# A change to a kernel

A Trainium2 kernel in raw Bass. Each change is traced through the code before it is run; then its result is given, and at the end why.

## The inputs

From the reference program:

~~~python
D_MODEL = 1024
BATCH = 1
SEQ = 256
DEPTH = 1
MEM_LEN = 256
D_CONV = D_MODEL
CONV_KERNEL = 31
D_SHORT = D_MODEL
SHORT_KERNEL = 3
D_POOL = D_MODEL
POOL_WINDOWS = (2, 4, 8, 16)
N_POOL_GROUPS = 4
POOL_GROUP = D_POOL // N_POOL_GROUPS
N_BRANCHES = 3
D_IN_PROJ = 2 * D_CONV + 3 * D_SHORT + D_POOL + N_BRANCHES * D_MODEL
N_XHEADS = 4
XHEAD_DIM = D_MODEL // N_XHEADS
N_EXPERTS = 32
TOP_K = 4
D_EXPERT = D_MODEL
SWIGLU_LIMIT = 7.0
SWIGLU_ALPHA = 1.702
EXPERT_BLOCK = 128
DEEPNORM_ALPHA = float((2 * DEPTH) ** 0.25)
DEEPNORM_BETA = float((8 * DEPTH) ** -0.25)
LN_EPS = 1e-5
DEPTH_2 = 2
HEAD_DIM = 64
N_SB_HEADS = 8
N_MOBA_HEADS = 8
N_ATT_HEADS = N_SB_HEADS + N_MOBA_HEADS
ATT_W = N_ATT_HEADS * HEAD_DIM
SB_QBLOCK = 128
MOBA_BLOCK = 256
MOBA_TOPK = 3
MOBA_QBLOCK = 32
N_RET_HEADS = 4
RET_DK = D_MODEL // N_RET_HEADS
RET_DV = 2 * RET_DK
RET_QK_W = N_RET_HEADS * RET_DK
RET_V_W = N_RET_HEADS * RET_DV
RET_CHUNK = 128
D_FF = -(-8 * D_MODEL // 768) * 256
def setup_inputs(seed=0):
    out = dict(first_inputs(seed))
    for name, value in second_inputs(seed + 1).items():
        if name != "x":
            out[name + "_2"] = value
    return out
def setup_inputs(seed=0):
    import zlib
    import numpy as np
    out = dict(_drawn_inputs(seed))
    spreads = {}
    factors = {'mem_ln_g': 4.962,
     'mem_ln_b': 2.891,
     'ln_a_b': 4.214,
     'b_a_out': 3.791,
     'b_gu': 8.0,
     'b_down': 8.0,
     'ret_gn_2': 2.883}
    for name, (base, spread) in spreads.items():
        noise = np.random.default_rng([zlib.crc32(name.encode()), seed]).standard_normal(out[name].shape)
        drawn = base * np.exp(spread * noise) if base else spread * noise
        out[name] = __import__('jax').numpy.asarray(drawn.astype(out[name].dtype))
    for name, factor in factors.items():
        out[name] = (out[name] * factor).astype(out[name].dtype)
    return out
~~~

## The kernel

This version passes the check below. Parts that the changes do not touch are left out, as marked.

~~~python
from contextlib import ExitStack
import concourse.bass as bass
import numpy as np
from concourse import mybir
F32 = mybir.dt.float32
F32R = mybir.dt.float32r
I32 = mybir.dt.int32
U32 = mybir.dt.uint32
ALU = mybir.AluOpType
ACT = mybir.ActivationFunctionType
AX_X = mybir.AxisListType.X
P = 128
D = 1024
T = 256
DC = D // P
TT = T // P
COLS = 512
RING = 4
HIGHS = 3
ERING = 6
HALF = COLS // 2
BANKS = 4
TAPS_A, TAPS_B = 31, 3
WINDOWS = (2, 4, 8, 16)
BAND = 2 * P + WINDOWS[-1]
# ... lines 26 to 32 stand in the diff
LN_EPS, RMS_EPS, GN_EPS = 1e-5, 1e-6, 1e-5
NEG = -1e30
FF = 2816
FC = FF // P
BIAS_ROUND = 1
ADA_SETS = (range(0, 12), range(12, 16), range(16, 24))
# ... lines 39 to 44 stand in the diff
PARAMS = [("b_in", 72), ("conv_a_w", TAPS_A * DC), ("conv_b_w", TAPS_B * DC), ("mem_ln_g", DC), ("mem_ln_b", DC),
          ("conv_a_b", DC), ("ln_a_g", DC), ("ln_a_b", DC), ("b_a_out", DC), ("pool_scale", DC), ("ln1_g", DC),
          ("ln1_b", DC), ("ln2_g", DC), ("ln2_b", DC), ("c_2", DC),
          ("norm_gains_2", 4 * DC), ("ret_gn_2", 16), ("ada_b_2", 96), ("b_gu", NEXP * 16)]
# ... lines 49 to 53 left out
CONST1 = [("ident", P), ("later", P), ("before", P), ("slot", P), ("band", len(WINDOWS) * BAND), ("router_b", NEXP)]
CONST2 = [("ret_cos", T), ("ret_sin", T), ("rope_cos", T), ("rope_sin", T), ("swap", P), ("strict", P), ("causal", P)]
C1, NC1, C2, NC2 = {}, 0, {}, 0
# ... lines 57 to 73 left out
class Plan:
    def __init__(self):
        self.tiles = []
        self.units = []
        self.groups = 0
        self.products = 0
        self.done = {}
# ... lines 81 to 87 left out
        t.slot = (t.n + self.shift) % RING
# ... lines 89 to 94 left out
    def block(self, parts, rows=D, token=False, before_last=None, by_half=False):
# ... lines 96 to 99 left out
        b.units = []
        for k0 in range(0, rows, D):
            k1 = min(k0 + D, rows)
            cut, at = [], 0
# ... lines 104 to 136 left out
def build_program(nc, a, consts1, consts2, decay, params, rows, out):
    with ExitStack() as ctx:
# ... lines 139 to 141 left out
        def sem(name):
            if name not in sems:
                sems[name] = ctx.enter_context(nc.semaphore(name))
            return sems[name]
# ... lines 146 to 149 left out
        ring = [sb(f"ring{i}", [P, DC, COLS]) for i in range(ERING)]
        slot_bytes = DC * COLS * 4
        ring_at = nc.sbuf_base - ERING * slot_bytes
        def alias(name, shape, offset):
            return nc.alloc_sbuf_tensor_at(name, shape, F32R, offset=offset)
# ... lines 155 to 161 stand in the diff
        arena = sb("arena", [P, 9 * DC * T])
        arena_at = nc.sbuf_base - 9 * DC * T * 4
        arena_r = alias("arena_r", [P, 9 * DC * T], arena_at)
        a_pad = sb("a_pad", [P, DC, T + TAPS_A - 1])
        cv_pad = sb("cv_pad", [P, DC, T + TAPS_B - 1])
# ... lines 167 to 173 left out
        silu_c = sb("silu_c", [P, 32 * DC + ADA_WIDTH - 1])
# ... lines 175 to 177 left out
        ada_acc = c1[:, C1["band"]:C1["band"] + 512]
        def big(i):
            return arena[:, i * DC * T:(i + 1) * DC * T].rearrange("p (c t) -> p c t", c=DC)
# ... lines 181 to 183 left out
        def pc(name, i=0, n=1):
            return par[:, PCOL[name] + i:PCOL[name] + i + n]
# ... lines 186 to 201 left out
        qT, attn = big(2), big(5)
        plan = Plan()
        w_in = a["w_in"][0]
        O_SIG, O_GB, O_GC, O_V, O_POOL, O_G = D, 2 * D, 3 * D, 4 * D, 5 * D, 6 * D
# ... lines 206 to 208 left out
        gb = [plan.block([(w_in, O_GB + 512 * i, 512)]) for i in range(2)]
        ada = []
        def products_of(n):
# ... lines 212 to 218 stand in the diff
                t = plan.tile([(a["ada_w_2"][i // 12][:, (i % 12) * 512:(i % 12) * 512 + 512], 0, DC)])
                if i in SUMMED:
                    t.freed = [("early_sum", DC * (SUMMED.index(i) + 1))]
                elif i < ADA_SETS[2].start:
                    t.freed = [("ada_product", products_of(i + 1))]
                else:
                    t.freed = [("ada_sum", DC * (i - ADA_SETS[2].start + 1))]
                ada.append(t)
# ... lines 227 to 238 left out
        pool_tile.freed = [("mm_done", plan.products)]
# ... lines 240 to 272 left out
        xo = []
# ... lines 274 to 280 left out
        N1, PRODUCTS1, UNITS1 = len(plan.tiles), plan.products, len(plan.units)
# ... lines 282 to 324 left out
        rk = [plan.block([(ret_w, D + 512 * i, 512)]) for i in range(2)]
        rv = [plan.block([(ret_w, 2 * D + 512 * i, 512)], token=True) for i in range(4)]
        rg, ret_turn = [], []
        for i in range(RH):
            rg.append(plan.block([(ret_w, 4 * D + 512 * i, 512)]))
            ret_turn.append(plan_products(2))
        ro = [plan.block([(a["ret_w_o_2"][0], 512 * i, 512)], rows=2 * D, token=True, by_half=i == 1) for i in range(2)]
        plan_feed_forward(1)
        plan.stop()
        loaded = [sem(f"loaded{i}") for i in range(RING)]
# ... lines 335 to 360 stand in the diff
        def is_steady(e, part):
            return places[e, part][0] == steady[part] and taken(e, part) - places[e, part][2] == 6
# ... lines 363 to 369 stand in the diff
            if isinstance(e, int):
                b, n = places[e, part][0:2]
                return b, n + behind[b]
            return steady[part], e
        last_slots = first_slots[0:2]
        def at(t):
            return ring[t.slot]
        def ahead(g):
            u = plan.unit_of[g]
            return min([u + HIGHS - 1] + [stop for stop in plan.stops if stop >= u])
        def raw_part(u):
            if u.token:
                return at(u.tile)[:, u.k_in:u.k_in + u.kc, :]
            return at(u.tile)[:, 0:u.kc, u.j * HALF:(u.j + 1) * HALF]
        def low_part(u):
            if u.token:
# ... lines 386 to 392 stand in the diff
        def wait_evac(eng, g):
            eng.wait_ge(evac[g % BANKS], g // BANKS + 1)
        def wait_evac_all(eng, blocks):
# ... lines 396 to 410 left out
        actT = cut(e0 + 3584, 512).rearrange("p (c j) -> p c j", c=DC)
        last_actT = cut(e0, 512).rearrange("p (c j) -> p c j", c=DC)
        y_s, GT = cut(e0 + 4096, 512), cut(e0 + 4608, 256)
# ... lines 414 to 424 stand in the diff
        top8 = beside_cut(320, 16).rearrange("p (i e) -> p i e", i=2)
        idxf = beside_cut(336, 16).rearrange("p (i e) -> p i e", i=2)
        negm, den, rden, cmax, over = (beside_cut(352 + 2 * k, 2) for k in range(5))
        MAXIT = T // CAP * NEXP
# ... lines 429 to 431 left out
        c2 = a_pad[:, :, :].rearrange("p c t -> p (c t)")
        soft_t = [c2[:, NC2:NC2 + 768].rearrange("p (h n) -> p h n", h=2),
                  cv_pad[:, :, :].rearrange("p c t -> p (c t)")[:, RH * T:RH * T + 768].rearrange("p (h n) -> p h n", h=2)]
        inner = [t[:, j, :] for t in soft_t for j in range(2)]
        dec = cv_pad[:, :, :].rearrange("p c t -> p (c t)")[:, 0:RH * T].rearrange("p (h t) -> p h t", h=RH)
# ... lines 437 to 459 left out
        rot_t = [cut(DC * T + 1024 * i, 1024).rearrange("p (h t) -> p h t", h=RH) for i in range(2)]
        gn_stats = rstd[:, 0:48].rearrange("p (h i s) -> p h i s", h=RH, i=TT)
        gn_moments = rstd[:, 48:64].rearrange("p (h i m) -> p h i m", h=RH, i=TT)
        gn_inv, gn_shift = (rstd[:, 64 + 8 * k:72 + 8 * k].rearrange("p (h i) -> p h i", h=RH) for k in range(2))
        ada_bank = (bank[7], bank[ada_group % BANKS], bank[6])
        beside = spare[:, :, :].rearrange("p j n -> p (j n)")
# ... lines 466 to 473 stand in the diff
            return ada_bank[s][:, 0:4 * n].rearrange("p (q i) -> p q i", q=4)
        def mod_cols(s):
            i = ADA_SETS[s]
            return [t[:, 4 * i.start:4 * i.stop].rearrange("p (i q) -> p q i", q=4) for t in (mod[:, :], pc("ada_b_2", 0, 96))]
        rows_1, rows_2, rows_3 = (arena[:, k * DC * T:(k + 1) * DC * T] for k in (6, 4, 8))
        row_end = cut(17408, D)
        gate_row, gate_diag = beside[:, 2 * D:3 * D], beside[:, 3 * D:4 * D]
        gated = [cut(DC * T + 512 * i, 512) for i in range(2)]
        junk, sums = cut(DC * T + 1024, D), small[:, 0:4]
# ... lines 483 to 490 left out
        def split(name, src, high, low, turned=False):
# ... lines 492 to 506 left out
        s_attn = split("attn", attn, split_big(2), split_big(5))
# ... lines 508 to 543 left out
        def _(sp):
            first, first_col, _ = plan.tiles[0].parts[0]
            for b in steady:
                if behind[b]:
                    sp.sem_inc(held_loaded[b], 16 * behind[b])
# ... lines 549 to 554 left out
            def load_tile(t):
# ... lines 556 to 558 left out
                for w, at_col, kc in t.parts[0 if t.n else 1:]:
                    if w is None:
                        sp.dma_start(ring[t.slot][:, :, 0:256],
                                     a["pool_w"][0].rearrange("g (k p) n -> p (g k) n", p=P)).then_inc(loaded[t.slot], 16)
                    else:
                        sp.dma_start(ring[t.slot][:, 0:kc, at_col:at_col + w.shape[1]],
                                     w.rearrange("(k p) n -> p k n", p=P)).then_inc(loaded[t.slot], 16)
            def gu_rows(e, k):
                return a["w_gu"][0][e, 2 * P * k:2 * P * (k + 1), :].rearrange("(p k) n -> p k n", p=P)
            def down_rows(e, k):
                return a["w_down"][0][e, 4 * P * k:4 * P * (k + 1), :].rearrange("(p k) n -> p k n", p=P)
            def expert_tile(e, part, b, row=None):
                if part < RING:
                    sp.dma_start(gu_held[b], gu_rows(e if row is None else row, part)).then_inc(held_loaded[b], 16)
                else:
                    sp.dma_start(down_held[b], down_rows(e if row is None else row, part - RING)).then_inc(
                        held_loaded[b], 16)
            first_home = {places[e, part][0]: (e, part) for _, e, part in reversed(first_tiles)
                          if places[e, part][2] is None}
# ... lines 578 to 583 stand in the diff
                load_tile(t)
            sp.dma_start(mem_tok, a["mem"].rearrange("(i p) f -> p i f", p=P)).then_inc(sem("mem_in"), 16)
            sp.dma_start(x_tok, a["x"].rearrange("(i p) f -> p i f", p=P)).then_inc(sem("x_tok_in"), 16)
            sp.dma_start(c1[:, :], consts1).then_inc(sem("c1_in"), 16)
            def lent_tile(i):
                if LENT.index(i):
                    sp.wait_ge(sem("early_sum"), DC * SUMMED.index(i))
# ... lines 591 to 604 stand in the diff
                if t.n == branch_out["a", 0].units[0].tile.n:
# ... lines 606 to 632 stand in the diff
                    sp.wait_ge(sem("tiles_taken"), before + 1)
                    expert_tile(e, part, b)
            sp.wait_ge(sem("rounds_ready"), 1)
            rest = sp.value_load(nrounds[0:1, 1:2], min_val=NEXP - 2, max_val=T // CAP * NEXP - 2)
            with sp.Fori(rounds_out, rest) as e:
                for part in range(RING):
                    sp.wait_ge(sem("tiles_taken"), taken(e + 2, part) - 5)
                    expert_tile(e + 2, part, steady[part], (e + 2) % NEXP)
                for part in (RING, RING + 1):
                    sp.wait_ge(sem("tiles_taken"), taken(e + 1, part) - 5)
                    expert_tile(e + 1, part, steady[part], (e + 1) % NEXP)
            for k, slot in enumerate(last_slots):
                sp.wait_ge(sem("tiles_taken"), taken(rest + 1, k) + 1)
                part = 4 - 2 * k
                sp.dma_start(down_held[slot][:, 0:part, :],
                             down_rows(NEXP - 1, k)[:, 0:part, :]).then_inc(held_loaded[slot], 16)
            sp.dma_start(down_held[last_slots[1]][:, 2:4, :], down_rows(NEXP - 1, 1)[:, 2:4, :]).then_inc(sem("last_rows"), 16)
            sp.wait_ge(sem("m_gather"), rest + 2)
            sp.dma_start(rows_3, rows[:, 4 * D:6 * D]).then_inc(sem("rows_in"), 16)
            for t in plan.tiles[N1:]:
# ... lines 653 to 658 stand in the diff
                load_tile(t)
            for i in range(TT):
                for o in range(2):
# ... lines 662 to 666 left out
        def _(pe):
# ... lines 668 to 671 left out
            def arrived(t):
                pe.wait_ge(loaded[t.slot], t.loaded)
            def split_ready(name):
                first, pieces = splits[name][0:2]
                pe.wait_ge(sem("x_split"), first + pieces - pieces // 2 + pieces // 4)
            def feature(b, x, units=(0, 1, 2, 3, 4, 5), turned=None):
                for u in [b.units[i] for i in units if i < len(b.units)]:
# ... lines 679 to 681 left out
                    high, low = high_part(u), low_part(u)
                    if turned and u is b.units[0]:
# ... lines 684 to 694 left out
                        for k in range(u.kc):
                            if k % 4 == 0:
                                pe.wait_ge(sem("x_split"), first + 3 + k // 4)
# ... lines 698 to 700 left out
                        mm.then_inc(sem("mm_done"), 1)
                        continue
                    for ch in range(2):
                        for k in range(u.kc):
# ... lines 705 to 707 left out
                            if ch == 0 and u.j == 0 and kk == b.kc // 2 and x[2]:
                                pe.wait_ge(sem("x_split"), x[2])
                            for n, (w, xs) in enumerate(((high, x[0]), (high, x[1]), (low, x[0]))):
                                mm = pe.matmul(acc_bank[:, ch * T:(ch + 1) * T], w[:, k, ch * P:(ch + 1) * P],
                                               xs[:, kk, :], start=kk + ch + n == 0, stop=kk == b.kc - 1 and n == 2,
                                               skip_group_check=True)
                    mm.then_inc(sem("mm_done"), 1)
            def token(b, x, ready=None, units=(0, 1, 2, 3, 4, 5)):
# ... lines 716 to 719 left out
                for u, i in steps:
                    g = b.groups[i]
                    high, low = high_part(u), low_part(u)
# ... lines 723 to 725 left out
                    for k in range(u.kc):
                        kk = u.k0 + k
                        if i == 0 and kk == b.kc // 2 and x[2]:
                            pe.wait_ge(sem("x_split"), x[2])
# ... lines 730 to 735 left out
                    mm.then_inc(sem("mm_done"), 1)
            def turn(t, between=None):
                for i in range(TT):
                    if i and between:
                        between()
                    pe.wait_ge(sem("tok_ready"), TT * t.n + i + 1)
                    for h in range(2):
# ... lines 743 to 750 left out
                        mm.then_inc(sem("mm_done"), 1)
# ... lines 752 to 763 left out
                        pe.wait_ge(sem("ln_sq"), 2 * n.n - 1 + c // (DC // 2))
                    mm = pe.matmul(bank[5][:, 0:T], n.mean[:, :], n.sq[:, c, :], start=c == 0, stop=c == DC - 1)
                mm.then_inc(sem("ln_var"), 1)
# ... lines 767 to 776 stand in the diff
            def early_rows(h):
                pe.wait_ge(sem("ones_at"), 1)
                pe.wait_ge(sem("early_sum"), DC * (SUMMED.index(SUM_ROWS[h][-1]) + 1))
                for q, i in enumerate(SUM_ROWS[h]):
                    mm = pe.matmul(ada_bank[0][32 * q:32 * q + 32, :], ones_at[:, ADA_SUMS - 1 - i:ADA_SUMS - 1 - i + 32],
                                   early_sums[SUMMED.index(i)], start=False, stop=False, skip_group_check=True)
                mm.then_inc(sem("early_row"), 1)
            def ada_rows(h):
# ... lines 785 to 787 left out
                for q in range(4):
                    at_col = ADA_SUMS - 1 - (4 * h + q)
# ... lines 790 to 806 left out
            for k, g in enumerate(pool_groups):
# ... lines 808 to 812 left out
                mm.then_inc(sem("mm_done"), 1)
            def pool_windows(i):
                for k in (2 * i, 2 * i + 1):
# ... lines 816 to 825 left out
                    mm.then_inc(sem("mm_done"), 1)
# ... lines 827 to 833 left out
            pe.wait_ge(sem("silu_c"), 1)
# ... lines 835 to 844 left out
            pe.wait_ge(sem("conv_step"), TAPS_A * DC)
# ... lines 846 to 878 left out
            def x_out(h):
# ... lines 880 to 885 left out
                mm.then_inc(sem("x_out"), 1)
# ... lines 887 to 908 left out
            pe.wait_ge(sem("router_in"), 32)
# ... lines 910 to 918 left out
            pe.matmul(bank[2][:, 0:NEXP], ones[:, :], mask[:, 1, :], start=False, stop=True).then_inc(sem("r_totals"), 1)
# ... lines 920 to 931 left out
                    pairs_of = xg_s[:, 2 * P * (c // 2):2 * P * (c // 2 + 1)].rearrange("p (m j) -> p j m", j=2)
                    mm = pe.transpose(bank[6][:, c * P:(c + 1) * P], pairs_of[:, c % 2, :], ident)
                mm.then_inc(sem("m_xturn"), 1)
# ... lines 935 to 947 stand in the diff
                for b in range(2):
                    pe.wait_ge(sem("m_gus"), it * 2 + (b + 1))
# ... lines 950 to 953 left out
            def turn_gates(e, dst=bank[5]):
                pe.wait_ge(sem("m_gsel"), e + 1)
                for i in range(TT):
                    mm = pe.transpose(dst[:, i * P:(i + 1) * P], Gsel[i], ident)
                mm.then_inc(sem("m_gturn"), 1)
# ... lines 959 to 971 stand in the diff
                pe.wait_ge(sem("m_act"), e * 2 + (1 + t))
                for j in range(4):
                    if j == 0:
                        pe.wait_ge(held_loaded[s], (loads_in + 1) * 16)
# ... lines 976 to 988 left out
            def scatter(e, begun=False, stop=True):
# ... lines 990 to 994 left out
                for q in range(4):
# ... lines 996 to 998 left out
                    pe.matmul(bank[4 + q][:, :], GT[o:o + 64, i * P:(i + 1) * P], y_s[o:o + 64, :],
                              start=not (begun or biased), stop=stop, skip_group_check=begun).then_inc(sem("m_scatter"), 1)
# ... lines 1001 to 1027 left out
            rest = pe.value_load(nrounds[0:1, 1:2], min_val=NEXP - 2, max_val=T // CAP * NEXP - 2)
# ... lines 1029 to 1038 left out
            pe.wait_ge(sem("m_xgT"), rest + 2)
            expert_gate_up(rest + 1, (0, 1))
            pe.wait_ge(sem("m_acc"), rest * 4 + 4)
# ... lines 1042 to 1044 left out
            pe.wait_ge(sem("m_gus"), rest * 2 + 4)
# ... lines 1046 to 1147 left out
            pe.wait_ge(sem("c2_in"), 32)
# ... lines 1149 to 1223 left out
            def ret_turned(h):
                pe.wait_ge(sem("gn_x"), h + 1)
                for q, g in enumerate(ret_turn[h]):
# ... lines 1227 to 1231 left out
                    mm.then_inc(sem("mm_done"), 1)
# ... lines 1233 to 1258 left out
        def _(act):
# ... lines 1260 to 1265 left out
            def high_until(n):
                while highs[0] <= n:
                    u = plan.units[highs[0]]
                    act.wait_ge(loaded[u.tile.slot], u.tile.loaded)
                    if u.n >= HIGHS:
                        act.wait_ge(sem("mm_done"), plan.units[u.n - HIGHS].done)
                    nc.scalar.activation(high_part(u), raw_part(u), ACT.Copy).then_inc(sem("w_high"), 1)
                    highs[0] += 1
            def split_high(name, turned=None, which=None):
                first, pieces, src, high, _ = splits[name]
                if first:
                    act.wait_ge(sem("x_split"), first)
                for k in which or range(pieces):
                    if turned:
                        wait_evac(act, turned.groups[k])
                    nc.scalar.activation(piece(high, k, pieces), piece(src, k, pieces), ACT.Copy).then_inc(sem("x_high"), 1)
            def complete(g):
                if g in plan.unit_of:
                    high_until(ahead(g))
                act.wait_ge(sem("mm_done"), plan.done[g])
# ... lines 1286 to 1318 left out
            def turn_out(t, i):
                g, parts = turned_part(t, i, 0)
                act.wait_ge(sem("mm_done"), plan.done[g])
# ... lines 1322 to 1331 left out
            def turn_out_last(t, name):
                g, parts = turned_part(t, 1, 0)
                act.wait_ge(sem("mm_done"), plan.done[g])
# ... lines 1335 to 1371 left out
            def norm_std(n):
# ... lines 1373 to 1375 left out
                nc.scalar.activation(rstd[:, :], bank[5][:, 0:T], ACT.Sqrt, scale=1.0 / D, bias=n.eps).then_inc(sem("ln_std"), 1)
            def ada_take(s):
                if s == 2:
                    act.wait_ge(sem("ada_row"), ADA_SUMS // 4)
                else:
                    act.wait_ge(sem("ada_product"), products_of(ADA_SETS[s].stop))
                if s == 0:
                    act.wait_ge(sem("early_row"), len(SUM_ROWS))
                if s:
                    act.wait_ge(sem("ada_reduced"), s)
                nc.scalar.activation(ada_acc, ada_bank[s][:, :], ACT.Copy).then_inc(sem("ada_taken"), 1)
# ... lines 1387 to 1389 left out
            for k in range(2):
# ... lines 1391 to 1393 left out
                nc.scalar.activation(high_part(first)[:, 4 * k:4 * k + 4, :], raw_part(first)[:, 4 * k:4 * k + 4, :],
                                     ACT.Copy).then_inc(sem("w_high" if k else "first_high"), 1)
# ... lines 1396 to 1399 left out
            nc.scalar.activation(silu_c[:, ADA_WIDTH - 1::32], pc("c_2", 0, DC), ACT.Silu).then_inc(sem("silu_c"), 1)
# ... lines 1401 to 1448 left out
            act.wait_ge(sem("mm_done"), plan.done[turn_mem.groups[3]])
# ... lines 1450 to 1495 left out
            def x_in(h):
                act.wait_ge(sem("x_out"), h + 1)
# ... lines 1498 to 1510 left out
            act.wait_ge(sem("x_oT"), XHEADS // 2)
# ... lines 1512 to 1515 left out
            act.wait_ge(sem("x_oT"), XHEADS)
# ... lines 1517 to 1535 left out
            def halves_in(it):
                act.wait_ge(sem("tiles_taken"), taken(it, RING - 1) + 1)
# ... lines 1538 to 1548 left out
            def outputs_in(e, src=bank[7]):
                act.wait_ge(sem("tiles_taken"), taken(e, RING + 1) + 1)
# ... lines 1551 to 1555 left out
            nc.scalar.activation(gateT[0:NEXP, :], bank[5][0:NEXP, 0:T], ACT.Copy).then_inc(sem("r_gateT_in"), 1)
# ... lines 1557 to 1561 left out
            rest = act.value_load(nrounds[0:1, 1:2], min_val=NEXP - 2, max_val=T // CAP * NEXP - 2)
# ... lines 1563 to 1574 left out
            act.wait_ge(sem("m_scatter"), rest * 4 + 4)
            gates_in(rest + 1, bank[1])
            act.wait_ge(sem("tiles_taken"), taken(rest, RING + 1) + 3)
# ... lines 1578 to 1745 left out
        def _(dve):
# ... lines 1747 to 1753 left out
            def low_until(n):
                while lows[0] <= n:
                    u = plan.units[lows[0]]
                    dve.wait_ge(sem("w_high"), u.n + 1)
                    V.tensor_tensor(low_part(u), raw_part(u), high_part(u).bitcast(F32), ALU.subtract).then_inc(sem("w_low"), 1)
                    lows[0] += 1
            def split_low(name, which=None):
                first, pieces, src, high, low = splits[name]
                for k in which or range(pieces):
                    dve.wait_ge(sem("x_high"), first + k + 1)
                    V.tensor_tensor(piece(low, k, pieces), piece(src, k, pieces), piece(high, k, pieces).bitcast(F32),
                                    ALU.subtract).then_inc(sem("x_split"), 1)
# ... lines 1766 to 1789 left out
            def conv_until(n):
                while taps[0] < n:
                    m = taps[0]
                    pair, tap, c = m // (2 * TAPS_A), m % (2 * TAPS_A) // 2, 2 * (m // (2 * TAPS_A)) + m % 2
                    if tap == 0:
                        wait_evac(dve, glu[pair].groups[1])
                        V.tensor_scalar(conv[:, c, :], a_pad[:, c, 0:T], pc("conv_a_w", c), pc("conv_a_b", c), ALU.mult,
                                        ALU.add).then_inc(sem("conv_step"), 1)
                    else:
                        dve.wait_ge(sem("conv_step"), m - 1)
                        V.scalar_tensor_tensor(out=conv[:, c, :], in0=a_pad[:, c, tap:tap + T],
                                               scalar=pc("conv_a_w", tap * DC + c), in1=conv[:, c, :], op0=ALU.mult,
                                               op1=ALU.add).then_inc(sem("conv_step"), 1)
# ... lines 1803 to 1836 left out
                V.tensor_scalar(t.scale[i], ident, inv[:, i:i + 1], None, ALU.mult).then_inc(sem("tok_ready"), 1)
            def turn_out(t, i):
                g, parts = turned_part(t, i, 1)
                dve.wait_ge(sem("mm_done"), plan.done[g])
# ... lines 1841 to 1843 left out
            def turn_out_last(t, name):
                g, parts = turned_part(t, 1, 1)
                dve.wait_ge(sem("mm_done"), plan.done[g])
                first, _, src, high, low = splits[name]
                dve.wait_ge(sem("x_split"), first)
# ... lines 1849 to 1854 left out
            def split_low_last(t, name):
                for k in (1, 2, 3):
                    if k == 2:
                        wait_evac(dve, t.block.groups[2])
                    if k == 3:
                        wait_evac(dve, t.block.groups[3])
                        dve.wait_ge(sem("turned_high_v"), 4 * (list(TURNED).index(name) + 1))
                    split_low(name, (k,))
            def add_tokens(t, blocks, op):
                for o, b in enumerate(blocks):
                    for i, g in enumerate(b.groups):
                        low_until(plan.unit_of[g] if o else min(ahead(g), units_of(*blocks)[-1]))
                        dve.wait_ge(sem("mm_done"), plan.done[g])
# ... lines 1868 to 1872 left out
                            normalise(t.src, i, x_tok).then_inc(sem("tok_ready"), 1)
# ... lines 1874 to 1879 left out
            def early_sum(n):
                for _ in range(n):
# ... lines 1882 to 1885 left out
                    if k == 0:
                        if i in LENT:
                            dve.wait_ge(sem("lent_in"), 16 * (LENT.index(i) + 1))
                        else:
                            dve.wait_ge(loaded[ada[i].slot], ada[i].loaded)
                        if m == 0:
                            dve.wait_ge(sem("silu_c"), 1)
                        if i == SUM_ROWS[1][0]:
                            dve.wait_ge(sem("early_row"), 1)
                        V.tensor_scalar(dst, w, c, None, ALU.mult).then_inc(sem("early_sum"), 1)
                    else:
                        dve.wait_ge(sem("early_sum"), early_steps[0])
                        V.scalar_tensor_tensor(out=dst, in0=w, scalar=c, in1=dst, op0=ALU.mult,
                                               op1=ALU.add).then_inc(sem("early_sum"), 1)
# ... lines 1900 to 1914 left out
            V.memset(silu_c[:, :], 0.0).then_inc(sem("silu_zero"), 1)
# ... lines 1916 to 1918 left out
            for k in range(2):
                split_low("x", (k,))
                dve.wait_ge(sem("w_high" if k else "first_high"), 1)
# ... lines 1922 to 1925 left out
            for i, b in enumerate(glu):
# ... lines 1927 to 1931 left out
                dve.wait_ge(sem("mm_done"), plan.done[g])
# ... lines 1933 to 1942 left out
            def gated_by(g, gate, op):
                wait_evac(dve, gate)
                dve.wait_ge(sem("mm_done"), plan.done[g])
# ... lines 1946 to 1948 left out
            def mix_in(name, k, i, j):
# ... lines 1950 to 1962 left out
                if name == "b":
                    wait_evac(dve, gate)
                    dve.wait_ge(sem("mm_done"), plan.done[g])
# ... lines 1966 to 1987 left out
            for i, b in enumerate(gb):
                for j, n in enumerate(units_of(b)):
# ... lines 1990 to 1992 left out
                    dve.wait_ge(sem("mm_done"), plan.done[g])
# ... lines 1994 to 2025 left out
                        normalise(mem_tok, j, mem_tok).then_inc(sem("tok_ready"), 1)
# ... lines 2027 to 2074 left out
            ins.then_inc(sem("x1_scaled"), 1)
            dve.wait_ge(sem("x1_scaled"), 1)
# ... lines 2077 to 2112 left out
            slot = k1("slot")
# ... lines 2114 to 2132 left out
                        ins = V.tensor_scalar(mask[:, i, :], k1("slot", NEXP), idxf[:, i, 0:1], None, ALU.is_equal)
                    else:
                        ins = V.scalar_tensor_tensor(out=mask[:, i, :], in0=k1("slot", NEXP),
                                                     scalar=idxf[:, i, k:k + 1], in1=mask[:, i, :],
                                                     op0=ALU.is_equal, op1=ALU.add)
# ... lines 2138 to 2142 left out
            V.tensor_tensor(h_tok[:, 1, :], t_2.src[:, 1, :], rows_2[:, 0:D], ALU.mult).then_inc(sem("h_gain"), 1)
# ... lines 2144 to 2151 left out
            V.tensor_tensor(h_tok[:, 1, :], h_tok[:, 1, :], rows_2[:, D:2 * D], ALU.add).then_inc(sem("h_tok"), 1)
            dve.wait_ge(sem("r_totals"), 1)
            V.tensor_reduce(cmax[:, 0:1], bank[2][:, 0:NEXP], AX_X, ALU.max).then_inc(sem("r_count"), 1)
# ... lines 2155 to 2184 left out
            def select_gated(it):
# ... lines 2186 to 2188 left out
                ins.then_inc(sem("m_gsel"), 1)
# ... lines 2190 to 2218 left out
            rest = dve.value_load(nrounds[0:1, 1:2], min_val=NEXP - 2, max_val=T // CAP * NEXP - 2)
# ... lines 2220 to 2227 left out
            dve.wait_ge(sem("m_gturn"), rest + 1)
# ... lines 2229 to 2255 left out
                    dve.wait_ge(sem("x_split"), splits[name][0] + splits[name][1])
# ... lines 2257 to 2340 left out
            dve.wait_ge(sem("c2_in"), 32)
# ... lines 2342 to 2384 left out
                        dve.wait_ge(sem("mm_done"), plan.done[g])
# ... lines 2386 to 2406 left out
            def feed_forward(layer):
                low_until(units_of(gate_up[layer][0])[1])
                gate_diags(2 * layer + 1, layer, 5, ("h1", "h3")[layer])
                for i, b in enumerate(gate_up[layer]):
# ... lines 2411 to 2415 left out
                    dve.wait_ge(sem("mm_done"), plan.done[g])
# ... lines 2417 to 2419 left out
                    high, low = (hidden[k][:, 2 * i:2 * i + 2, :] for k in range(2))
# ... lines 2421 to 2495 left out
                    dve.wait_ge(sem("mm_done"), plan.done[g])
# ... lines 2497 to 2517 left out
            pool.wait_ge(sem("mm_done"), xo[1].units[1].done)
# ... lines 2519 to 2528 left out
def _constants():
    i = np.arange(P)
    t = np.arange(T)
    one = {
# ... lines 2533 to 2535 left out
        "slot": np.tile(np.arange(CAP), (P, 2)),
# ... lines 2537 to 2554 left out
    decay = [np.where(diff >= 0, np.exp(g * np.maximum(diff, 0)), 0.0) * XD ** -0.5 for g in gamma]
    return one, two, np.concatenate(decay, axis=1).astype(np.float32)
# ... lines 2557 to 2559 left out
def kernel(**inputs):
# ... lines 2561 to 2570 left out
    one, two, decay = _constants()
# ... lines 2572 to 2582 left out
~~~

## The check

Each version is built for the chip and then run in the instruction-level simulator with its race detector on. The run must end, and the outputs must be finite and agree with the reference within bounds. A version can fail by a data race, a semaphore race, a deadlock, NaN or inf, wrong values, a read of memory that it has not written, or a refusal by the build. The simulator fills memory that was never written with NaN and refuses most reads of bytes that still belong to an earlier tile. The race detector takes semaphore waits and drains, with what follows from them, as order. Queue order serves between TensorE's matmuls and transposes, except in the row-tile case below; on another engine it does not order a compute instruction's write after an earlier compute instruction's read, whatever the distance. It also counts as data races, when nothing orders them, two engines on one PSUM bank and 32-partition quadrant, reads included; two matmuls from different row tiles of one tiling mode into one bank and quadrant; and two Pool instructions in which different Q7 cores both read or both write the same 16 partitions, the cores being counted from each operand's start partition. A wait on an engine's compute instruction covers its earlier compute instructions. Most reads of SBUF or PSUM bytes last written under another tensor's name are refused, padding included.

## Change 1, to the kernel above

~~~diff
--- before.py
+++ after.py
@@ -26,7 +26,7 @@
 XHEADS, XD = 4, 256
 NEXP, TOPK = 32, 4
 CAP = 64
-EXTRA_USES = 15
+EXTRA_USES = 20
 FAR = 1.0e6
 LIMIT, SWISH = 7.0, 1.702
 ALPHA = 2.0 ** 0.25
@@ -39,6 +39,7 @@
 ADA_SUMS = len(ADA_SETS[2])
 ADA_WIDTH = 12
 SUMMED, LENT = (2, 3, 4, 5, 7), (2, 4, 5)
+PARTED = 10
 SUM_ROWS = ((2, 3, 4, 5), (7,))
 HD = 64
 RH, RV = 4, 512
@@ -155,7 +156,7 @@
         ring_low = [alias(f"ring_low{i}", [P, DC, COLS], ring_at + i * slot_bytes) for i in range(RING)]
         w_high = [alias(f"w_high{i}", [P, DC, HALF], ring_at + RING * slot_bytes + i * slot_bytes // 2) for i in range(2)]
         w_high.append(sb("w_high2", [P, DC, HALF], F32R))
-        router_f = nc.alloc_sbuf_tensor_at("router_f", [P, DC * HALF], F32, offset=nc.sbuf_base - DC * HALF * 4)
+        w_high2_f = nc.alloc_sbuf_tensor_at("w_high2_f", [P, DC * HALF], F32, offset=nc.sbuf_base - DC * HALF * 4)
         x_high, x_low = (alias(n, [P, DC, T], ring_at + (RING + 1) * slot_bytes + i * slot_bytes // 2)
                          for i, n in enumerate(("x_high", "x_low")))
         spare = sb("spare", [P, 2, 2 * D])
@@ -212,7 +213,7 @@
             return len([i for i in range(n) if i not in SUMMED])
         def ada_tiles(n):
             for _ in range(n):
-                if len(ada) in LENT:
+                if len(ada) in LENT or len(ada) == PARTED:
                     ada.append(None)
                     continue
                 i = len(ada)
@@ -335,26 +336,35 @@
         evac = [sem(f"evacuated{i}") for i in range(BANKS)]
         last_of = {plan.tiles[n].slot: n for n in range(N1)}
         first_slots = sorted(last_of, key=last_of.get)
-        SPARE, UNDER, FRONT = ERING, ERING + 1, ERING + 2
+        SPARE, UNDER, FRONT, SPLIT = ERING, ERING + 1, ERING + 2, ERING + 3
         flat = [ring[k][:, :, :].rearrange("p c n -> p (c n)") for k in range(ERING)]
         flat += [spare[:, :, :].rearrange("p j n -> p (j n)"), arena[:, 6 * DC * T:8 * DC * T], arena[:, 0:2 * DC * T]]
         gu_held = [f.rearrange("p (k n) -> p k n", k=2) for f in flat]
         down_held = [f.rearrange("p (k n) -> p k n", k=4) for f in flat]
-        held_loaded = [sem(f"expert_loaded{i}") for i in range(len(flat))]
+        split_held = [a_pad[:, :, :].rearrange("p c t -> p (c t)")[:, 0:2 * D], w_high2_f[:, :]]
+        held_loaded = [sem(f"expert_loaded{i}") for i in range(len(flat) + 1)]
+        def gu_cols(b, j, at_col):
+            return split_held[j][:, at_col:at_col + 512] if b == SPLIT else gu_held[b][:, j, at_col:at_col + 512]
+        def down_cols(b, j, at_col):
+            at_split = D * (j % 2) + at_col
+            return split_held[j // 2][:, at_split:at_split + 512] if b == SPLIT else down_held[b][:, j, at_col:at_col + 512]
+        def landed(b, n):
+            return 16 * n * (2 if b == SPLIT else 1)
         steady = first_slots + [RING, RING + 1]
         def taken(e, part):
             return (6 * e + part - 2 if part < RING else 6 * e + part + 4) if not isinstance(e, int) or e else (
                 part if part < RING else part + 4)
-        first_held = [UNDER, SPARE, RING + 1] + first_slots + [RING, FRONT]
+        first_held = [UNDER, SPARE, RING + 1] + first_slots + [RING, FRONT, SPLIT]
         steady_from = NEXP // 2
         first_tiles = sorted((taken(e, part), e, part) for e in range(steady_from + 1) for part in range(6))
         first_tiles = first_tiles[0:taken(steady_from + 1, 0)]
-        places, loads, held_by, extra, step = {}, [0] * len(flat), {}, 0, 0
+        places, loads, held_by, extra, step = {}, [0] * len(held_loaded), {}, 0, 0
         for n, e, part in first_tiles:
-            while first_held[step % len(first_held)] >= ERING and extra == EXTRA_USES:
+            while (first_held[step % len(first_held)] >= ERING and extra == EXTRA_USES) or (
+                    first_held[step % len(first_held)] == SPLIT and step >= len(first_held)):
                 step += 1
             b = first_held[step % len(first_held)]
-            step, extra = step + 1, extra + (b >= ERING)
+            step, extra = step + 1, extra + (ERING <= b < SPLIT)
             loads[b] += 1
             places[e, part] = b, loads[b], held_by.get(b)
             held_by[b] = n
@@ -363,7 +373,7 @@
         rounds_out = min(e for e in range(steady_from) if all(
             is_steady(m, part) for m in range(e + 2, steady_from) for part in range(RING)) and all(
             is_steady(m, part) for m in range(e + 1, steady_from) for part in (RING, RING + 1)))
-        behind = [0] * len(flat)
+        behind = [0] * len(held_loaded)
         for part, b in enumerate(steady):
             behind[b] = steady_from - 1 - places[steady_from - 1, part][1]
         def place(e, part):
@@ -386,7 +396,7 @@
                 return ring_low[u.tile.slot][:, u.k_in:u.k_in + u.kc, :]
             return ring_low[u.tile.slot][:, 0:u.kc, u.j * HALF:(u.j + 1) * HALF]
         def high_part(u):
-            high = w_high[u.n % HIGHS]
+            high = w_high[(u.n + HIGHS - UNITS1) % HIGHS]
             if u.token:
                 return high[:, :, :].rearrange("p c n -> p (c n)").rearrange("p (k n) -> p k n", n=COLS)[:, 0:u.kc, :]
             return high[:, 0:u.kc, :]
@@ -414,11 +424,11 @@
         Ssel = [cut(e0 + 4864 + 64 * i, 64) for i in range(2)]
         Gsel = [cut(e0 + 4992 + 128 * i, 128) for i in range(2)]
         r0 = e0 + 5248
-        rw = a_pad[:, :, :].rearrange("p c t -> p (c t)")[:, NC2:NC2 + 256].rearrange("p (k e) -> p k e", k=DC)
+        rw = pc("conv_a_w", 0, 256).rearrange("p (k e) -> p k e", k=DC)
         gateT = cut(r0 + 512, 256)
         bdown = cv_pad[:, :, :].rearrange("p c t -> p (c t)")[:, RH * T:RH * T + D]
         def beside_cut(o, n):
-            return router_f[:, o:o + n]
+            return cv_pad[:, :, :].rearrange("p c t -> p (c t)")[:, o:o + n]
         def pair32(k):
             return beside_cut(64 * k, 64).rearrange("p (i e) -> p i e", i=2)
         lg, mask, ex, gates, posr = [pair32(k) for k in range(5)]
@@ -466,8 +476,9 @@
         ada_sums = beside[:, 0:2 * D].rearrange("p (s n) -> p s n", s=4)
         lent = beside.rearrange("p (k n) -> p k n", k=DC)
         cv_flat = cv_pad[:, :, :].rearrange("p c t -> p (c t)")
+        parted = (big(1), big(3))
         early_sums = [cv_flat[:, RH * T:RH * T + COLS], cv_flat[:, RH * T + COLS:RH * T + 2 * COLS], ada_acc,
-                      c2[:, NC2 + 256:NC2 + 256 + COLS], ada_acc]
+                      cv_flat[:, 0:COLS], ada_acc]
         gate_banks = ((4, 6), (4, 5), (4, 5), (4, 5))
         def ada_cols(s):
             n = len(ADA_SETS[s])
@@ -578,6 +589,14 @@
             def first_tile(b):
                 e, part = first_home[b]
                 expert_tile(e, part, b)
+            def split_tile(k):
+                e, part = first_home[SPLIT]
+                if part < RING:
+                    w = a["w_gu"][0][e, 2 * P * part:2 * P * (part + 1), :].rearrange("(p k) n -> p k n", p=P)[:, k, :]
+                    sp.dma_start(split_held[k], w).then_inc(held_loaded[SPLIT], 16)
+                else:
+                    w = down_rows(e, part - RING)[:, 2 * k:2 * k + 2, :]
+                    sp.dma_start(split_held[k].rearrange("p (k n) -> p k n", k=2), w).then_inc(held_loaded[SPLIT], 16)
             load_tile(plan.tiles[0])
             sp.dma_start(par[:, :], params).then_inc(sem("par_in"), 16)
             for t in plan.tiles[1:4]:
@@ -591,14 +610,23 @@
                 sp.dma_start(lent, a["ada_w_2"][0][:, 512 * i:512 * i + 512].rearrange("(k p) n -> p k n", p=P)).then_inc(
                     sem("lent_in"), 16)
             for t in plan.tiles[4:N1]:
+                if t is ada[SUM_ROWS[1][0]]:
+                    sp.wait_ge(sem("early_sum"), DC * (SUMMED.index(LENT[-1]) + 1))
+                    first_tile(SPARE)
+                    sp.wait_ge(sem("conv_step"), TAPS_A * DC)
+                    split_tile(0)
+                if t.n == xo[0].units[0].tile.n:
+                    sp.wait_ge(sem("x1_scaled"), 1)
+                    first_tile(UNDER)
                 if t.n == xv[1].units[0].tile.n + 1:
                     sp.wait_ge(sem("mixed"), 12)
                     sp.dma_start(rows_1, rows[:, 0:2 * D]).then_inc(sem("rows_in"), 16)
                 if t.n == xq[1].units[0].tile.n + 1:
                     sp.wait_ge(sem("conv_step"), TAPS_A * DC)
                     sp.wait_ge(sem("cvb_step"), TAPS_B * DC)
-                    sp.dma_start(c2[:, 0:NC2], consts2).then_inc(sem("c2_in"), 16)
-                    sp.dma_start(dec, decay.rearrange("p (h t) -> p h t", h=RH)).then_inc(sem("c2_in"), 16)
+                    sp.wait_ge(sem("early_row"), 1)
+                    sp.dma_start(rw, a["router_w"][0].rearrange("(k p) e -> p k e", p=P)).then_inc(sem("router_in"), 16)
+                    sp.dma_start(bdown[0:NEXP, :], a["b_down"][0]).then_inc(sem("router_in"), 16)
                 load_tile(t)
                 if t.n == xk[0].units[0].tile.n:
                     lent_tile(2)
@@ -606,27 +634,30 @@
                     lent_tile(4)
                 if t.n == mix[1].units[0].tile.n:
                     lent_tile(5)
-                if t.n == xo[0].units[0].tile.n:
-                    sp.wait_ge(sem("early_sum"), DC * (SUMMED.index(LENT[-1]) + 1))
-                    first_tile(SPARE)
                 if t.n == xo[1].units[0].tile.n:
-                    sp.wait_ge(sem("x1_scaled"), 1)
-                    first_tile(UNDER)
                     sp.wait_ge(sem("mm_done"), xq[1].units[1].done)
                     first_tile(RING + 1)
                     sp.wait_ge(sem("x_scores"), XHEADS)
                     sp.dma_start(rows_2, rows[:, 2 * D:4 * D]).then_inc(sem("rows_in"), 16)
-            sp.wait_ge(sem("x_split"), s_attn[2])
-            sp.dma_start(rw, a["router_w"][0].rearrange("(k p) e -> p k e", p=P)).then_inc(sem("router_in"), 16)
-            sp.dma_start(bdown[0:NEXP, :], a["b_down"][0]).then_inc(sem("router_in"), 16)
-            for slot in first_slots:
+            def slot_tile(slot):
                 for name, value in plan.tiles[last_of[slot]].freed:
                     sp.wait_ge(sem(name), value)
                 first_tile(slot)
-            sp.wait_ge(sem("mm_done"), xo[1].units[1].done)
+            sp.wait_ge(sem("x_out"), XHEADS)
+            for k, home in enumerate(parted):
+                c0 = 512 * PARTED + HALF * k
+                sp.dma_start(home, a["ada_w_2"][0][:, c0:c0 + HALF].rearrange("(k p) n -> p k n", p=P)).then_inc(
+                    sem("parted_in"), 16)
+            slot_tile(first_slots[1])
+            slot_tile(first_slots[0])
+            sp.wait_ge(sem("mm_done"), xo[1].units[0].done)
             first_tile(RING)
+            slot_tile(first_slots[2])
+            split_tile(1)
             sp.wait_ge(sem("tok_ready"), TT * (t_2.n + 1))
+            sp.wait_ge(sem("ada_product"), products_of(PARTED + 1))
             first_tile(FRONT)
+            slot_tile(first_slots[3])
             for n, e, part in first_tiles:
                 b, _, before = places[e, part]
                 if before is not None and n < taken(rounds_out + 2, 0):
@@ -653,6 +684,10 @@
                 if t.n < N1 + RING:
                     k = first_slots.index(t.slot)
                     sp.wait_ge(sem("tiles_taken"), taken(rest + 1, k) + (7 if t.slot in last_slots else 1))
+                if t.n == N1 + RING:
+                    sp.wait_ge(sem("m_gsel"), rest + 2)
+                    sp.dma_start(c2[:, 0:NC2], consts2).then_inc(sem("c2_in"), 16)
+                    sp.dma_start(dec, decay.rearrange("p (h t) -> p h t", h=RH)).then_inc(sem("c2_in"), 16)
                 if t.n == down[1][0].units[0].tile.n:
                     sp.wait_ge(sem("ret_split"), RH)
                     sp.dma_start(row_end, rows[:, 6 * D:7 * D]).then_inc(sem("rows_in"), 16)
@@ -767,10 +802,18 @@
             def ada_product(i, chunks=range(DC)):
                 s = [i in members for members in ADA_SETS].index(True)
                 j, last = i - ADA_SETS[s].start, i == ADA_SETS[s].stop - 1
-                arrived(ada[i])
+                if i != PARTED:
+                    arrived(ada[i])
                 for k in chunks:
                     o, at_col = 32 * (k % 4), 32 * k + ADA_WIDTH - 1 - j
-                    mm = pe.matmul(ada_bank[s][o:o + 32, :], silu_c[:, at_col:at_col + 32], at(ada[i])[:, k, :],
+                    shifted = silu_c[:, at_col:at_col + 32]
+                    if i == PARTED:
+                        for h, home in enumerate(parted):
+                            pe.wait_ge(sem("parted_in"), 32)
+                            mm = pe.matmul(ada_bank[s][o:o + 32, HALF * h:HALF * (h + 1)], shifted, home[:, k, :],
+                                           start=False, stop=False, skip_group_check=True)
+                        continue
+                    mm = pe.matmul(ada_bank[s][o:o + 32, :], shifted, at(ada[i])[:, k, :],
                                    start=j == 0 and k < 4, stop=last and k >= 4, skip_group_check=True)
                 if chunks[-1] == DC - 1:
                     mm.then_inc(sem("ada_product"), 1)
@@ -935,13 +978,13 @@
             def expert_gate_up(it, tiles):
                 for n in tiles:
                     b_in, loads_in = place(it, n)
-                    pe.wait_ge(held_loaded[b_in], loads_in * 16)
+                    pe.wait_ge(held_loaded[b_in], landed(b_in, loads_in))
                     for j in range(2):
                         k = 2 * n + j
                         for b in range(2):
                             for o in range(2):
                                 mm = pe.matmul(bank[b][64 * o:64 * o + 64, :], xgT[:, k // 4, k % 4, :],
-                                               gu_held[b_in][:, j, D * o + 512 * b:D * o + 512 * b + 512],
+                                               gu_cols(b_in, j, D * o + 512 * b),
                                                start=k == 0, stop=k == DC - 1)
                     mm.then_inc(sem("tiles_taken"), 1)
             def turn_halves(it):
@@ -959,13 +1002,13 @@
             def down_proj(e, tiles=(0, 1), dst=bank[7]):
                 for t in tiles:
                     b_in, loads_in = place(e, RING + t)
-                    pe.wait_ge(held_loaded[b_in], loads_in * 16)
+                    pe.wait_ge(held_loaded[b_in], landed(b_in, loads_in))
                     pe.wait_ge(sem("m_act"), e * 2 + (1 + t))
                     for j in range(4):
                         k = 4 * t + j
                         for o in range(2):
                             mm = pe.matmul(dst[64 * o:64 * o + 64, :], actT[:, k, :],
-                                           down_held[b_in][:, j, 512 * o:512 * o + 512], start=k == 0, stop=k == DC - 1)
+                                           down_cols(b_in, j, 512 * o), start=k == 0, stop=k == DC - 1)
                     mm.then_inc(sem("tiles_taken"), 1)
             def down_last(e, t):
                 s, loads_in = place(e, t)
~~~

### Trace

1. Hunks in order.
 - EXTRA_USES goes 15 to 20; PARTED = 10 is new. `router_f` is renamed `w_high2_f`, same bytes.
 - `ada_tiles` gives tile 10 no ring tile.
 - Place SPLIT = 9 is new: a_pad columns 0:2048 plus w_high2. It brings `gu_cols`, `down_cols`, `landed` and ten `expert_loaded` semaphores.
 - The placing loop uses SPLIT once. `high_part` is rotated by UNITS1.
 - `rw` moves to par, the router scratch to cv_pad, and early sum 5 to cv_flat[0:512].
 - SP: SPARE, UNDER, rw/bdown loads and split half 0 come earlier. The slot loads are reordered, tile 10 goes into big(1) and big(3) under `parted_in`, and c2/dec are loaded in the second part.
 - PE: `ada_product` gets a branch for tile 10, and the expert matmuls use the new accessors.

2. Placing, first ten. Sorted `taken` gives n=0..3 for (0,0..3), 4..7 for (1,0..3), 8 for (0,4) and 9 for (0,5). `first_held` gives UNDER, SPARE, RING+1, fs0, fs1, fs2, fs3, RING, FRONT, SPLIT. So SPLIT holds the down tile (0,5), and `flat`, with nine entries, is never indexed by 9: `first_tile` is never called on SPLIT and both accessors branch on it.

3. SPLIT contents. `split_tile(k)` takes `down_rows(0, 1)[:, 2*k:2*k+2, :]`, [128,2,1024], into 2048 columns. The reader at j uses `split_held[j // 2]` at 1024*(j%2)+512*o. For j=0,1 that is half 0 and for j=3 half 1, second row, which matches. Each half adds 16 and the PE waits for `landed` = 32, the full total, so neither half can stand in for the other. a_pad has 8*286 = 2288 columns, so 2048 fit. w_high2 has 8*256 = 2048.

4. Placing, later. After n=9, extra = 3. Each further nine tiles use three extras: n=10..54 brings it to 18, n=55 and 56 to 20. Then RING+1 gets 57 and fs0 gets 58. Part 0 has n = 6m-2, and 58 = 6*10-2, so the alignment with `steady` holds. Does the distance of 6 hold early enough? fs0 at 64 (m=11), RING+1 at 63, RING at 68 (e=10). Parts 0..3 are steady from m=11, parts 4 and 5 from e=10, so rounds_out = 9. The static loads cover n < taken(11,0) = 64, and the loop starts with (11,0..3) and (10,4..5) at n=68,69. No tile is missed or doubled.

5. Counts. fs0 is loaded at 3,13,22,31,40,49,58,64,70,76,82,88: twelve, so behind = 3. RING has thirteen loads up to 98, behind 2. RING+1 has fourteen up to 99, behind 1. None is negative, and wait value 16*15 at e=15 agrees. `behind` has ten entries, so place(0,5) gives 1+0.

6. Rotation. Unit UNITS1-1 uses index 2, UNITS1-2 index 1, UNITS1-3 index 0. With xo[1] last, its second unit reads w_high2 and its first unit w_high[1]. `first_tile(RING)` after `xo[1].units[0].done` is then safe for both halves of ring[4]. Negative arguments stay in range under Python's modulo. The reuse distance is still three units, so `u.n - HIGHS` still names the previous user.

7. Is w_high2 free at `split_tile(1)`? It stands after `slot_tile(first_slots[2])`, whose `freed` wait covers that slot's last tile. If that is xo[1]'s tile or a later product, its second unit is done. The tile order between xo[0] and N1 is left out. Slot 1 being served before slot 0 suggests alternating xo and ada tiles, which fits, but the lines do not show it.

8. Names. The DMA writes `w_high2_f` and PE reads `w_high2_f`; the second part rewrites `w_high2` by ACTIVATE before reading it. par, cv_pad and arena are used under their own names.

9. rw in par. conv_a_w has 31*8 = 248 columns and rw needs 256, so 8 columns of conv_b_w go too. Both `conv_step` 248 and `cvb_step` 24 are waited for first, which closes it.

10. cv_pad. bdown covers 1024:2048, over early sums 2 and 3. `sp.wait_ge(sem("early_row"), 1)` orders it after `early_rows(0)`. Early sum 5 covers 0:512, read by that same row step. Router scratch there starts on DVE after its own `early_row` wait at i=7. Its printed cuts end at column 362; three further lines are left out, and a bound of 1024 seems ample. Early sum 5 follows sums 2 and 3, which already overwrite higher convolution channels.

11. c2 and dec. Their DMA overwrites the SPLIT half and the scratch. SP has waited for `tiles_taken` of the last round, `m_gather` rest+2 and `m_gsel` rest+2, so the (0,5) matmuls and the selections are over. The printed readers wait for `c2_in` 32, in the second part only. Two DMAs still make 32.

12. Tile 10. The products write bank 7 in column tiles 32*(k%4), columns 0:256 and 256:512, with start False. Product 0 has started the four quadrants over the whole bank with k<4. The PSUM page of the Trainium skill says a matmul without the first flag adds where the bit is set, so this accumulates. Product 11 gives stop. `parted_in` reaches 32 only with both halves. Shapes: home[:, k, :] is [128,256], fp32 like the ring.

13. Are big(1) and big(3) free after `x_out` 4? The attention matmuls of every head are done then. FRONT covers big(0) and big(1), and it waits for `tok_ready` and `ada_product` 6 (tiles 0,1,6,8,9,10), so product 10 is read before the overwrite. Whether a residual lives in big(1) until then is in left-out lines.

14. Deadlock. SP now waits for `x1_scaled` before loading xo[0], and for `early_row` 1 after xq[1]. early_row needs lent tile 5, issued after mix[1]. ACT may look two units ahead at xo[0], which would hurt only if DVE needed a query evacuation before x1_scaled. The printed lines show no such chain. `ada_product(10)` before the last `x_out` on PE would also hang, yet its call is left out.

15. Weighing. Every count that can be formed agrees: 20 extras land exactly on the steady phase, and SPLIT and `parted_in` have full waits. The riskiest new access is the write of w_high2 by `split_tile(1)`, closed by the `freed` wait in `slot_tile(first_slots[2])` if that slot ends with xo[1]. A deadlock from the earlier SP waits comes next, then a race on big(1)/big(3). None is shown, so a pass is forecast.

Verdict before the run: it passes the check (chance of passing: 66 in 100).

### Result

The version passed the check. It also gave the right result on a Trainium2 chip.

## Why change 1 passed

A near version failed with a data race:

~~~text
RaceCondition: Single-core race (core 0)
WRITE(arena) without proper synchronization with prior op READ(arena) which is PE instruction #2966, but this WRITE is only synchronized with PE instructions through #2965. The current op is SDMA packets on HWDGE queue of SP (qSPDynamicHW) engines 0,1,2,3,4,5,6,7,8,9,10,11,12,13,14,15 (#74 on engine 0).
Prior Instruction I-3776 :  PE Matmult wait:S[parted_in]>=32 out=[dt.float32@pair1_set+512:[[1024, 32], [1, 256]]] in=[dt.float32@arena_set+2048:[[18432, 128], [1, 256]], dt.float32@silu_c_set+1:[[267, 128], [1, 32]]] start_tensor_calc=False stop_tensor_calc=False tile_size=(128, 32) tile_position=(0, 0) 
[cut]
~~~

From that version to this one:

~~~diff
--- before.py
+++ after.py
@@ -656,4 +656,5 @@
             split_tile(1)
             sp.wait_ge(sem("tok_ready"), TT * (t_2.n + 1))
+            sp.wait_ge(sem("ada_product"), products_of(PARTED + 1))
             first_tile(FRONT)
             slot_tile(first_slots[3])
~~~

The easiest place to break is `first_tile(FRONT)`. FRONT is `arena[:, 0:2 * DC * T]`, columns 0 to 4095. Tile 10's first half lies in `big(1)`, columns 2048 to 4095, and PE reads it in `ada_product`. `sp.wait_ge(sem("tok_ready"), TT * (t_2.n + 1))` does not cover those reads.

The added `sp.wait_ge(sem("ada_product"), products_of(PARTED + 1))` does. It waits for 6, the products 0, 1, 6, 8, 9 and 10. The increment sits on the last matmul of each product, and a wait on a PE instruction covers its earlier ones.

The near version lacks only that line. Its message names the pair: an SP-queue DMA writing `arena` against PE matmul #2966, which waits on `parted_in` and reads `arena_set+2048`, that is 8 * 256, the start of `big(1)`. `silu_c_set+1` is `at_col` for k = 0, i = 10: 0 + 12 - 1 - 10. So #2966 is tile 10's first matmul, and the other waits reached only #2965.

The rule comes from the check's statement and the message: a DMA write needs a semaphore wait, or a drain with what follows from it, covering a compute engine's earlier reads. The DMA skill page agrees that such waits happen on the issuing sequencer, before dispatch.

The trace in hindsight. The forecast was right, and step 13 decided it: FRONT "waits for `tok_ready` and `ada_product` 6", "so product 10 is read before the overwrite".

Step 6 is right: "`first_tile(RING)` after `xo[1].units[0].done`". The code waits for `xo[1].units[0].done`. With xo[1] last, as the step assumed, that wait alone covers the reader of `w_high[1]`. That xo[1] is last rests on the left-out unit order; the pass settles it for the simulator.

Steps 7 and 15 rest on left-out tile order. Steps 13 and 14 leave the use of `big(1)` and `big(3)` and the PE call order open, and step 10 guesses at three left-out lines. The passing run settles these doubts for the checker.

To carry over. When weight data is lent a buffer that a later DMA refills, check that the refill waits for the last PE read of the lent data. Read the exact block named in each wait before calling it enough.
